# A change to a kernel

A Trainium2 kernel in Tile. Each change is traced through the code before it is run; then its result is given, and at the end why.

## The inputs

From the reference program:

~~~python
D_MODEL = 1024
BATCH = 1
SEQ = 256
DEPTH = 1
DEC_BATCH = 1
DEC_SEQ = 1024
PAST_LEN = 128
RET_HEADS = 4
RET_DK = 256
RET_DV = 256
RET_QK_W = RET_HEADS * RET_DK
RET_V_W = RET_HEADS * RET_DV
RET_CHUNK = 128
ROPE_BASE = 10000.0
POOL_WINDOWS = (2, 4, 8, 16)
POOL_GROUPS = 4
POOL_GW = 256
POOL_W = POOL_GROUPS * POOL_GW
MEM_TOKENS = 256
MEM_HEADS = 4
MEM_HD = 256
MEM_W = MEM_HEADS * MEM_HD
N_BRANCH = 3
D_FF = 2816
CONV_W = 3
EPS = 1e-6
IN_SPLITS = (RET_QK_W, 2 * RET_QK_W, 2 * RET_QK_W + RET_V_W, 2 * RET_QK_W + 2 * RET_V_W,
             2 * RET_QK_W + 2 * RET_V_W + POOL_W, 2 * RET_QK_W + 2 * RET_V_W + POOL_W + MEM_W)
IN_COLS = 2 * RET_QK_W + 2 * RET_V_W + POOL_W + MEM_W + N_BRANCH * D_MODEL
kernel_name = "hybrid_retention_pool_memory_encoder"
_drawn_inputs = setup_inputs
def setup_inputs(seed: int = 0) -> dict:
    key = jax.random.key(seed)
    ks = jax.random.split(key, 26)
    f32 = jnp.float32
    def nrm(k, shape, scale):
        return jax.random.normal(k, shape, f32) * scale
    def gain(k, shape):
        return 1.0 + 0.05 * jax.random.normal(k, shape, f32)
    decay_base = jnp.log(2.0 ** (5.0 + jnp.arange(RET_HEADS, dtype=f32)) - 1.0)
    L = DEPTH
    return {
        "x_prompt": nrm(ks[0], (BATCH, SEQ, D_MODEL), 1.0),
        "x_sample": nrm(ks[1], (DEC_BATCH, DEC_SEQ, D_MODEL), 1.0),
        "mem_prompt": nrm(ks[2], (BATCH, MEM_TOKENS, D_MODEL), 1.0),
        "mem_sample": nrm(ks[3], (DEC_BATCH, MEM_TOKENS, D_MODEL), 1.0),
        "g_mix_pre": gain(ks[4], (L, D_MODEL)),
        "g_mix_post": gain(ks[5], (L, D_MODEL)),
        "g_mem": gain(ks[6], (L, D_MODEL)),
        "w_in": nrm(ks[7], (L, D_MODEL, IN_COLS), D_MODEL ** -0.5),
        "decay_fwd": decay_base[None, :] + 0.1 * jax.random.normal(ks[8], (L, RET_HEADS), f32),
        "decay_bwd": decay_base[None, :] + 0.1 * jax.random.normal(ks[9], (L, RET_HEADS), f32),
        "ret_gn": gain(ks[10], (L, RET_V_W)),
        "w_ret_out": nrm(ks[11], (L, RET_V_W, D_MODEL), RET_V_W ** -0.5),
        "pool_w": nrm(ks[12], (L, POOL_GROUPS, POOL_GW, POOL_GW), POOL_GW ** -0.5),
        "pool_scale": gain(ks[13], (L, POOL_W)),
        "w_pool_out": nrm(ks[14], (L, POOL_W, D_MODEL), POOL_W ** -0.5),
        "w_mem_kv": nrm(ks[15], (L, D_MODEL, 2 * MEM_W), D_MODEL ** -0.5),
        "w_mem_out": nrm(ks[16], (L, MEM_W, D_MODEL), MEM_W ** -0.5),
        "w_o": nrm(ks[17], (L, D_MODEL, D_MODEL), D_MODEL ** -0.5),
        "g_ffn_pre": gain(ks[18], (L, D_MODEL)),
        "g_ffn_post": gain(ks[19], (L, D_MODEL)),
        "w_up": nrm(ks[20], (L, D_MODEL, 2 * D_FF), D_MODEL ** -0.5),
        "conv_w": nrm(ks[21], (L, CONV_W, 2 * D_FF), CONV_W ** -0.5),
        "conv_b": nrm(ks[22], (L, 2 * D_FF), 0.02),
        "w_down": nrm(ks[23], (L, D_FF, D_MODEL), D_FF ** -0.5),
    }
def setup_inputs(seed=0):
    import zlib
    import numpy as np
    out = dict(_drawn_inputs(seed))
    spreads = {}
    factors = {'g_mem': 8.0, 'conv_b': 3.553, 'ret_gn': 8.0, 'pool_scale': 8.0}
    for name, (base, spread) in spreads.items():
        noise = np.random.default_rng([zlib.crc32(name.encode()), seed]).standard_normal(out[name].shape)
        drawn = base * np.exp(spread * noise) if base else spread * noise
        out[name] = __import__('jax').numpy.asarray(drawn.astype(out[name].dtype))
    for name, factor in factors.items():
        out[name] = (out[name] * factor).astype(out[name].dtype)
    return out
~~~

## The kernel

This version passes the check below. Parts that the changes do not touch are left out, as marked.

~~~python
from contextlib import ExitStack
import concourse.bass as bass
import concourse.tile as tile
from concourse import mybir
from concourse._compat import with_exitstack
from concourse.masks import make_identity
F32 = mybir.dt.float32
F32R = mybir.dt.float32r
I32 = mybir.dt.int32
AF = mybir.ActivationFunctionType
ALU = mybir.AluOpType
AX = mybir.AxisListType
PSUM = bass.MemoryType.PSUM
DRAM = bass.MemoryType.DRAM
P = 128
D = 1024
TP = 256
TS = 1024
T = TP + TS
KC = D // P
NT = T // P
H = 4
HD = 256
MEM = 256
TM = 2 * MEM
C = 256
NCH = T // C
DFF = 2816
NF = DFF // P
# ... lines 30 to 32 left out
PAD = 16
PW = PAD + TP + PAD + TS + PAD
PCOLS = PW - 2 * PAD
SLOT = 2 * 2 * 642
PK = {}
_o = 0
for _n, _w in (("g_mix_pre", KC), ("g_mem", KC), ("g_ffn_pre", KC), ("ret_gn", KC), ("pool_scale", KC),
               ("conv_w", 2 * NF * 3), ("conv_b", 2 * NF), ("decay_fwd", H), ("decay_bwd", H)):
# ... lines 41 to 45 left out
for _n, _w in ([("ip1", 2), ("cm1j", 2), ("cmi", 2), ("j", 2)]
               + [(f"s{w}", w // 2) for w in WINDOWS] + [(f"e{w}", w // 2 - 1) for w in WINDOWS]):
    KCN[_n] = (_o, _w)
    _o += _w
KC_W = _o
class Weights:
    RAW, RING = 2, 4
    def __init__(self, nc, pool, srcs):
        self.nc, self.pool, self.srcs = nc, pool, srcs
# ... lines 55 to 60 stand in the diff
            self.nc.sync.dma_start(out=t, in_=self.srcs[self.n_load])
            self.raw[self.n_load] = t
            self.n_load += 1
    def split(self):
        if not self.can_split():
            return
        if self.n_split >= self.n_load:
            self.load()
        h = self.pool.tile([P, 1024], F32R, tag="wh", name="wh", bufs=self.RING)
        l = self.pool.tile([P, 1024], F32R, tag="wl", name="wl", bufs=self.RING)
        self.split_to(h[:], l[:])
        self.hl[self.n_split - 1] = (h, l)
# ... lines 73 to 79 stand in the diff
        self.load()
        self.split()
    def take(self, n=1):
        self.n_done = self.n_taken
        while self.n_split < self.n_taken + n:
            self.split()
        out = [self.hl.pop(self.n_taken + i) for i in range(n)]
        self.n_taken += n
        while self.n_split < self.n_taken + 2 and self.can_split():
            self.split()
        return out
    def can_split(self):
        return self.n_split < min(self.limit, self.load_limit, self.n_done + self.RING)
@with_exitstack
def encoder(ctx: ExitStack, tc: tile.TileContext, a: dict):
# ... lines 95 to 101 stand in the diff
    def slot(shape, dt=F32R):
        n = slots["n"]
        slots["n"] += 1
        pool, tag, bufs = (big, "b", 8) if n % 10 < 8 else (slots["bx"], "bx", 2)
        t = pool.tile([P, SLOT], dt, tag=tag, name=tag, bufs=bufs)
        size = 1
        for s in shape:
            size *= s
        v = t[:, 0:size]
        names = "abcd"[:len(shape)]
        if len(shape) > 1:
            v = v.rearrange(f"p ({' '.join(names)}) -> p {' '.join(names)}",
                            **{k: s for k, s in zip(names[1:], shape[1:])})
        return v
    def hilo(src, hi, lo, scale=None):
        if scale is None:
            nc.scalar.activation(hi, src, AF.Copy)
            nc.vector.tensor_tensor(out=lo, in0=src, in1=hi.bitcast(F32), op=ALU.subtract)
        else:
            nc.scalar.activation(hi, src, AF.Copy, scale=scale)
            nc.vector.scalar_tensor_tensor(out=lo, in0=src, scalar=scale, in1=hi.bitcast(F32),
                                           op0=ALU.mult, op1=ALU.subtract)
    def mm3(out, ah, al, bh, bl, first, last):
        nc.tensor.matmul(out, ah, bh, start=first, stop=False)
        nc.tensor.matmul(out, ah, bl, start=False, stop=False)
        nc.tensor.matmul(out, al, bh, start=False, stop=last)
    def rsqrt(pool, v, n, mul):
# ... lines 129 to 131 left out
        nc.vector.tensor_scalar(out=x, in0=v, scalar1=mul, scalar2=EPS, op0=ALU.mult, op1=ALU.add)
        nc.vector.tensor_scalar(out=y[:].bitcast(I32), in0=x[:].bitcast(I32), scalar1=1, scalar2=None,
                                op0=ALU.logical_shift_right)
        nc.vector.tensor_scalar(out=y[:].bitcast(I32), in0=y[:].bitcast(I32), scalar1=-1.0,
                                scalar2=float(0x5F3759DF), op0=ALU.mult, op1=ALU.add)
        for _ in range(3):
            nc.vector.tensor_tensor(out=t, in0=y[:], in1=y[:], op=ALU.mult)
            nc.vector.scalar_tensor_tensor(out=t, in0=t[:], scalar=-0.5, in1=x[:], op0=ALU.mult, op1=ALU.mult)
            nc.vector.scalar_tensor_tensor(out=y, in0=t[:], scalar=1.5, in1=y[:], op0=ALU.add, op1=ALU.mult)
        return y
    def rsqrt_act(pool, v, between=None):
# ... lines 143 to 151 left out
        nc.vector.scalar_tensor_tensor(out=y, in0=t[:], scalar=1.5, in1=y[:], op0=ALU.add, op1=ALU.mult)
        return y
    w_in = a["w_in"]
    srcs = [a["w_kv"][i] for i in range(16)]
    srcs += [w_in[40 + i] for i in range(8)]
    srcs += [w_in[16 + i] for i in range(8)]
    for h in range(H):
        srcs += [w_in[32 + 2 * h], w_in[33 + 2 * h], w_in[2 * h], w_in[2 * h + 1]]
    srcs += [w_in[8 + i] for i in range(8)]
    srcs += [w_in[24 + i] for i in range(8)]
    srcs += [w_in[48 + i] for i in range(24)]
    srcs += [a["w_mem_out"][i] for i in range(8)]
# ... lines 164 to 175 stand in the diff
    warm = const.tile([P, 1], F32, name="warm")
    nc.scalar.activation(warm, ident[:, 0:1], AF.Exp)
    pk = const.tile([P, PK_W], F32, name="pk")
    kc = const.tile([P, KC_W], F32, name="kc")
    def col(name, i=0, n=1):
        o, _ = PK[name]
        return pk[:, o + i:o + i + n]
    def kcol(name):
        o, w = KCN[name]
        return kc[:, o:o + w]
    km_d = [dram.tile([P, 2, TM], F32, name=f"km{h}") for h in range(H)]
    vm_d = [dram.tile([P, 4, HD], F32, name=f"vm{h}") for h in range(H)]
    q_d = [dram.tile([P, NCH, 2, C], F32, name=f"qd{h}") for h in range(H)]
    k_d = [dram.tile([P, NCH, 2, C], F32, name=f"kd{h}") for h in range(H)]
    v_d = [dram.tile([P, NCH, 2, HD], F32, name=f"vd{h}") for h in range(H)]
    g_d = [dram.tile([P, 2, T], F32, name=f"gd{h}") for h in range(H)]
    st_d = [dram.tile([P, 6, 2, HD], F32, name=f"std{h}") for h in range(H)]
    om_d = [dram.tile([P, 2, T], F32, name=f"omd{h}") for h in range(H)]
    yp_d = [dram.tile([P, 2, T], F32, name=f"ypd{h}") for h in range(H)]
    yr_d = [dram.tile([P, 2, T], F32, name=f"yrd{h}") for h in range(H)]
# ... lines 196 to 201 stand in the diff
        for g in list(bg) if step else ():
            try:
                next(g)
            except StopIteration:
                bg.remove(g)
    def drain():
        while bg:
            tick()
    zs = ExitStack()
    ps_mm = zs.enter_context(tc.tile_pool(name="ps_mm", bufs=4, space=PSUM))
    ps_ch = zs.enter_context(tc.tile_pool(name="ps_ch", bufs=4, space=PSUM))
    ds = ExitStack()
    dec = ds.enter_context(tc.tile_pool(name="dec", bufs=1))
# ... lines 215 to 230 left out
    p0 = ExitStack()
    s0 = p0.enter_context(tc.tile_pool(name="s0", bufs=1))
    nc.sync.dma_start(out=pk, in_=a["pk"])
    memT = []
    for c2 in range(4):
        t = s0.tile([P, 2, 2, TM], F32R, name=f"memT{c2}")
        for e in range(2):
            r = s0.tile([P, TM], F32, tag="mtr", name="mtr", bufs=4)
            nc.sync.dma_start(out=r, in_=a["memT"][:, 2 * c2 + e, :])
            if c2 == 0 and e == 0:
                ws.load()
            hilo(r[:], t[:, e, 0, :], t[:, e, 1, :], col("g_mem", 2 * c2 + e))
            memT.append(t[:, e])
            if c2 == 0 and e == 0:
                ws.split()
    mss = s0.tile([P, 4], F32, name="mss")
    mrb = s0.tile([P, TM], F32, name="mrb")
    xss = s0.tile([P, NT], F32, name="xss")
    def load_x(src, n=D, eng=nc.gpsimd):
        r = s0.tile([P, T], F32, tag="xr", name="xr", bufs=4)
        eng.dma_start(out=r[:, 0:n], in_=src)
# ... lines 252 to 265 left out
    def x_stats():
        rs = {i: load_x(a["x"][i]) for i in range(2)}
# ... lines 268 to 288 left out
        def scale(c):
# ... lines 290 to 348 left out
    with tc.tile_pool(name="st0", bufs=3) as stp:
# ... lines 350 to 370 left out
        for h in range(H):
            w2 = ws.take(2)
            for j in range(2):
                b = mmb(2, HD)
                for i in range(2):
                    ts = slice((2 * j + i) * P, (2 * j + i + 1) * P)
                    for c in range(KC):
                        wh, wl = (w[:, (c % 4) * HD:(c % 4 + 1) * HD] for w in w2[c // 4])
                        mm3(b[:, i, :], memT[c][:, 0, ts], memT[c][:, 1, ts], wh, wl, c == 0, c == KC - 1)
                o = stp.tile([P, TM], F32, tag="st", name="st")
                for i in range(2):
                    nc.scalar.activation(o[:, i * HD:(i + 1) * HD], b[:, i, :], AF.Copy,
                                         scale=mrs[:, 2 * j + i:2 * j + i + 1])
# ... lines 384 to 388 left out
    def fm_groups(wh, wl, src, groups=GROUPS):
        for o, n in groups:
            b = mmb(n)
            for c in range(KC):
                cs = slice(c * P, (c + 1) * P)
                mm3(b, wh[:, cs], wl[:, cs], src[c][:, 0, o:o + n], src[c][:, 1, o:o + n], c == 0, c == KC - 1)
            yield o, n, b
    def fm_kouter(wh, wl, src):
        bs = [mmb(n) for _, n in GROUPS]
        for c in range(KC):
            cs = slice(c * P, (c + 1) * P)
# ... lines 400 to 406 left out
    def mem_chain():
# ... lines 408 to 429 left out
        def scores(n):
# ... lines 431 to 433 left out
            for i in range(2):
                for d in range(2):
                    ts = slice(i * P, (i + 1) * P)
# ... lines 437 to 472 left out
        for _ in range(4):
# ... lines 474 to 476 left out
        while 0 not in mq:
# ... lines 478 to 515 left out
    for h in range(H):
        w2 = ws.take(2)
        for j in range(NCH):
            b = mmb(2, HD)
            for i in range(2):
                ts = slice((2 * j + i) * P, (2 * j + i + 1) * P)
                for c in range(KC):
                    wh, wl = (w[:, (c % 4) * HD:(c % 4 + 1) * HD] for w in w2[c // 4])
# ... lines 524 to 535 left out
    def pool_chain():
        pieces = ((PAD, 0, TP), (PAD + TP + PAD, TP, TS))
        for g, w in enumerate(WINDOWS):
# ... lines 539 to 544 left out
            for c in range(2):
# ... lines 546 to 548 left out
                cur, lo, hi = x, PAD - 8, PW - PAD + 7
                step = 1
                while step < w:
# ... lines 552 to 556 left out
                    else:
                        k = step // 2
                        lo, hi = lo + k, hi - k
# ... lines 560 to 600 left out
        (wh, wl), = ws.take()
# ... lines 602 to 613 left out
    def rotary_unit(dst):
        w2 = ws.take(2)
        for (o, n, b1), (_, _, b2) in zip(fm_groups(*w2[0], hT), fm_groups(*w2[1], hT)):
# ... lines 617 to 635 left out
    def state_chain(sp):
# ... lines 637 to 639 left out
        def load(n):
            if n < len(jobs):
                h, c = jobs[n]
                kr[n] = sp.tile([P, 2, C], F32, tag="k1", name="k1", bufs=2)
                vr[n] = sp.tile([P, 2, HD], F32, tag="v1", name="v1", bufs=2)
                nc.sync.dma_start(out=kr[n], in_=k_d[h][:, c])
                nc.sync.dma_start(out=vr[n], in_=v_d[h][:, c])
# ... lines 647 to 661 left out
        def product(n):
            h, c = jobs[n]
            k, (drs, v) = kt.pop(n), vt.pop(n)
            lo, hi = drs[0], drs[-1] + 1
            bs = [chb(hi - lo, HD) for _ in range(2)]
            for d in range(2):
                ds = slice(d * P, (d + 1) * P)
                for i in range(2):
                    mm3(bs[d], k[:, 0, i, ds], k[:, 1, i, ds], v[:, 0, i, lo:hi, :], v[:, 1, i, lo:hi, :],
                        i == 0, i == 1)
            for dr in drs:
                cd = cdec[:, dr * H + h:dr * H + h + 1]
                s = sp.tile([P, 2, HD], F32, tag=f"sb{c}" if dr else "sf", name="s", bufs=1 if dr else 2)
                for d in range(2):
                    b = bs[d][:, dr - lo, :]
                    if dr or c == 1:
                        nc.scalar.activation(s[:, d, :], b, AF.Copy)
                    else:
                        nc.vector.scalar_tensor_tensor(out=s[:, d, :], in0=sf[h][:, d, :], scalar=cd, in1=b,
                                                       op0=ALU.mult, op1=ALU.add)
                if dr == 0:
                    sf[h] = s
                    nc.gpsimd.dma_start(out=st_d[h][:, c - 1], in_=s[:])
                else:
                    sb[c] = s
                    if c == NCH - 1:
                        nc.gpsimd.dma_start(out=st_d[h][:, 5], in_=s[:])
                        for c2 in (NCH - 2, NCH - 3):
                            nc.vector.scalar_tensor_tensor(out=sb[c2], in0=sb[c2 + 1][:], scalar=cd, in1=sb[c2][:],
                                                           op0=ALU.mult, op1=ALU.add)
                            nc.gpsimd.dma_start(out=st_d[h][:, 3 + c2 - 2], in_=sb[c2][:])
        load(0)
        load(1)
        for _ in range(4):
# ... lines 696 to 703 left out
    with tc.tile_pool(name="rgp", bufs=1) as rp:
# ... lines 705 to 716 left out
    def ret_chain(rp):
        jobs = [(h, c) for h in range(H) for c in range(NCH)]
        raw, qkv, st, sts, yn = {}, {}, {}, {}, {}
        def sides(c):
            return ([0] if c > 1 else []) + ([1] if 0 < c < NCH - 1 else [])
        def load(n):
            if n >= len(jobs):
                return
            h, c = jobs[n]
            r = raw[n] = {}
            for nm, src in (("q", q_d[h][:, c]), ("k", k_d[h][:, c]), ("v", v_d[h][:, c])):
                r[nm] = rp.tile([P, 2, C], F32, tag=f"{nm}r", name="qkvr")
                nc.sync.dma_start(out=r[nm], in_=src)
            r["g"] = rp.tile([P, 2, C], F32, tag="gr", name="gr", bufs=3)
            nc.sync.dma_start(out=r["g"], in_=g_d[h][:, :, c * C:(c + 1) * C])
# ... lines 732 to 739 left out
        def split(n):
# ... lines 741 to 743 left out
            for nm in ("k", "q", "v"):
                q[nm] = rp.tile([P, 2, 2, C], F32R, tag=f"{nm}hl", name="qkvhl", bufs=1 if nm == "k" else 2)
# ... lines 746 to 762 left out
        def output(n):
# ... lines 764 to 766 left out
            for i in range(2):
                ts = slice(i * P, (i + 1) * P)
# ... lines 769 to 771 left out
            src = bi
            drs = sides(c)
            if drs:
                s = sts.pop(n)
                lo, hi = drs[0], drs[-1] + 1
                nc.scalar.activation(y, bi, AF.Copy)
                src = y
                for i in range(2):
                    ts = slice(i * P, (i + 1) * P)
# ... lines 781 to 790 left out
            for i in range(2):
                nc.vector.bn_stats(out=bs[:, i, :], in_=src[:, i, :])
                nc.vector.bn_aggr(out=ag[:, i, :], in_=bs[:, i, :])
            rs = rsqrt(rp, ag[:, :, 1], 2, 1.0)
            for i in range(2):
                nc.vector.tensor_scalar(out=y[:, i, :], in0=src[:, i, :], scalar1=ag[:, i, 0:1],
                                        scalar2=rs[:, i:i + 1], op0=ALU.subtract, op1=ALU.mult)
        def transp(n):
            h, c = jobs[n]
            y = yn.pop(n)
# ... lines 801 to 805 left out
            nc.vector.tensor_tensor(out=o, in0=b, in1=raw.pop(n)["g"][:], op=ALU.mult)
            nc.gpsimd.dma_start(out=yr_d[h][:, :, c * C:(c + 1) * C], in_=o[:])
        load(0)
# ... lines 809 to 812 left out
        load(1)
        yield
        for n in range(len(jobs)):
# ... lines 816 to 822 left out
            load(n + 2)
# ... lines 824 to 826 left out
    def gate_unit(m, pool, step):
        (wh, wl), = ws.take()
        for o, n, b in fm_groups(wh, wl, hT):
            gate_out(m, pool, o, n, b)
            tick(step and (n == 512 or m == 0))
    def gate_out(m, pool, o, n, b):
        y = pool.tile([P, 512], F32, tag="gate", name="gate", bufs=3) if pool else stile(n)
        nc.scalar.activation(y[:, 0:n], b, AF.Sigmoid)
        nc.gpsimd.dma_start(out=gate_d[m][:, o:o + n], in_=y[:, 0:n])
    rs_ = ExitStack()
    rp = rs_.enter_context(tc.tile_pool(name="rtp", bufs=1))
    bg.append(ret_chain(rp))
    m = 0
    while bg:
        gate_unit(m, rp, True)
# ... lines 842 to 848 stand in the diff
    acc = [accp.tile([P, T], F32, name=f"acc{i}") for i in range(KC)]
    def xtile():
        return op.tile([P, D], F32, tag="x", name="x", bufs=3)
    def stile(n):
        if n == 512:
            return op.tile([P, 512], F32, tag="h2s", name="h2s", bufs=2)
        return op.tile([P, 256], F32, tag="gate256", name="gate256")
    def load_branch(src, cs):
        out = []
        for c in cs:
            s = slot([2, T])
            for o in (0, T // 2):
                r = xtile()
                nc.sync.dma_start(out=r[:, 0:T // 2], in_=src[c // 2][:, c % 2, o:o + T // 2])
                hilo(r[:, 0:T // 2], s[:, 0, o:o + T // 2], s[:, 1, o:o + T // 2])
            out.append(s)
        return out
    def load_wo(n):
        out = []
        while ws.n_split < wo_at:
            ws.split()
        for _ in range(n):
            s = slot([2, D])
            if ws.n_split >= ws.n_load:
                ws.load()
            ws.split_to(s[:, 0, :], s[:, 1, :])
            out.append(s)
        return out
    def gain(src):
        t = op.tile([P, D], F32, tag="gpost", name="gpost")
        nc.sync.dma_start(out=t, in_=src.to_broadcast([P, D]))
# ... lines 880 to 882 left out
    for c in range(2, KC):
        nc.sync.dma_start(out=acc[c], in_=om_d[c // 2][:, c % 2, :])
    while m < 23:
        gate_unit(m, None, False)
        m += 1
    (wh, wl), = ws.take()
    groups = fm_kouter(wh, wl, hT)
    for c in range(2, KC):
        s = slot([2, T])
        hilo(acc[c][:], s[:, 0, :], s[:, 1, :])
        nxt.append(s)
    for o, n, b in groups:
        gate_out(23, None, o, n, b)
        ws.tick()
    zs.close()
    ps_f = ctx.enter_context(tc.tile_pool(name="ps_f", bufs=8, space=PSUM))
    ps_mm = ps_f
    def merge(br, m, o, n, b, gt):
        if br == 2:
            nc.vector.tensor_tensor(out=acc[m][:, o:o + n], in0=b, in1=gt[:, 0:n], op=ALU.mult)
        else:
            nc.vector.tensor_tensor(out=gt[:, 0:n], in0=b, in1=gt[:, 0:n], op=ALU.mult)
            nc.vector.tensor_tensor(out=acc[m][:, o:o + n], in0=acc[m][:, o:o + n], in1=gt[:, 0:n], op=ALU.add)
    def load_gate(br, m, o, n):
        gt = stile(n)
        nc.sync.dma_start(out=gt[:, 0:n], in_=gate_d[br * 8 + m][:, o:o + n])
        return gt
    for bi, (br, _) in enumerate(branches):
        bT = nxt
        for m in range(KC):
            (wh, wl), = ws.take()
            if m in (0, KC - 1):
                gts = [load_gate(br, m, o, n) for o, n in GROUPS]
                groups = fm_kouter(wh, wl, bT)
                if m:
                    if br:
                        nxt += load_branch(branches[bi + 1][1], range(2, KC))
                    else:
                        wo += load_wo(KC - 4)
                        late = list(zip(groups, gts))
                        groups = ()
                for (o, n, b), gt in zip(groups, gts):
                    merge(br, m, o, n, b, gt)
                    ws.tick()
            else:
                gts = [load_gate(br, m, *GROUPS[0]), None, load_gate(br, m, *GROUPS[2])]
                for i, (o, n, b) in enumerate(fm_groups(wh, wl, bT)):
                    if i == 0:
                        gts[1] = load_gate(br, m, *GROUPS[1])
                    merge(br, m, o, n, b, gts[i])
                    ws.tick()
            if m == KC - 3:
                if br:
                    nxt = load_branch(branches[bi + 1][1], range(2))
                else:
                    wo = load_wo(2)
# ... lines 939 to 945 stand in the diff
        ss = op.tile([P, 3], F32, tag="ss", name="ss", bufs=2)
        for i in range(2):
            nc.vector.tensor_tensor(out=u[:, i * 512:(i + 1) * 512], in0=bs[i], in1=gpost[:, i * 512:(i + 1) * 512],
                                    op=ALU.mult)
            nc.scalar.activation(bs[i], bs[i], AF.Square, scale=D ** -0.5, accum_out=ss[:, i:i + 1])
        yield
        nc.vector.scalar_tensor_tensor(out=ss[:, 0:1], in0=ss[:, 0:1], scalar=EPS, in1=ss[:, 1:2],
                                       op0=ALU.add, op1=ALU.add)
        rs = rsqrt_act(op, ss[:, 0:1])
        yield
        nc.vector.scalar_tensor_tensor(out=x, in0=u[:], scalar=rs[:, 0:1], in1=x[:], op0=ALU.mult, op1=ALU.add)
        nc.gpsimd.dma_start(out=x2_d[t][:], in_=x[:])
        yield
        nc.scalar.activation(v, x[:], AF.Square, scale=D ** -0.5, accum_out=ss[:, 2:3])
        yield
        nc.vector.tensor_scalar(out=ss[:, 2:3], in0=ss[:, 2:3], scalar1=EPS, scalar2=None, op0=ALU.add)
        r2 = rsqrt_act(op, ss[:, 2:3])
        yield
        nc.vector.tensor_scalar(out=v, in0=x[:], scalar1=r2[:, 0:1], scalar2=None, op0=ALU.mult)
        yield
        yield
        for hf in range(2):
            b = fbank()[:].rearrange("p (a b) -> p a b", b=P)
            for i in range(4):
                c = 4 * hf + i
                nc.tensor.transpose(b[:, i, :], v[:, c * P:(c + 1) * P], ident[:])
            s = op.tile([P, 4, P], F32, tag="h2s", name="h2s", bufs=2)
# ... lines 973 to 990 stand in the diff
    def acc_split(n):
        if n < len(order):
            t, c = order[n]
            l = lh[n] = lp.tile([P, 2, P], F32R, tag="lh", name="lh", bufs=LA + 1)
            hilo(acc[c][:, t * P:(t + 1) * P], l[:, 0, :], l[:, 1, :])
    def step():
        for g in list(bg):
            try:
                next(g)
            except StopIteration:
                bg.remove(g)
    def late_merge(i):
        (o, n, b), gt = late[i]
        merge(0, KC - 1, o, n, b, gt)
# ... lines 1005 to 1012 stand in the diff
        acc_split(n + LA)
        l = lh.pop(n)
        for i in range(2):
            cs = slice(i * 512, (i + 1) * 512)
            mm3(bs[i], l[:, 0, :], l[:, 1, :], wo[c][:, 0, cs], wo[c][:, 1, cs], c == 0, c == KC - 1)
        step()
        if c == KC - 2:
            x = xtile()
            nc.sync.dma_start(out=x, in_=a["x"][t])
        if t == 0:
            if c in (0, 1):
                late_merge(c + 1)
# ... lines 1025 to 1067 stand in the diff
    def last_gain(i, hf, b, res):
        cs = slice(hf * 512, (hf + 1) * 512)
        nc.vector.tensor_tensor(out=res[i][:, cs], in0=b, in1=gpost2[0][:, cs], op=ALU.mult)
    def close_tile(t, res, rs, x):
        for h in range(2):
            cs = slice(h * 512, (h + 1) * 512)
            nc.vector.scalar_tensor_tensor(out=res[:, cs], in0=res[:, cs], scalar=rs, in1=x[:, cs],
                                           op0=ALU.mult, op1=ALU.add)
            (nc.sync if h == 0 else nc.scalar if t == NT - 1 else nc.gpsimd).dma_start(out=a["out"][t][:, cs], in_=res[:, cs])
    def load_x2(t):
        x = xtile()
        nc.sync.dma_start(out=x, in_=x2_d[t][:])
        return x
    def close_first(res, ss):
        yield
        nc.vector.tensor_tensor(out=ss[:, 0, :], in0=ss[:, 0, :], in1=ss[:, 1, :], op=ALU.add)
        rs = rsqrt(fp, ss[:, 0, :], 5, 1.0)
        xs = {0: load_x2(0)}
        yield
        for i in range(5):
            if i < 4:
# ... lines 1089 to 1143 stand in the diff
            mm3(bs[i], gl[:, 0, ts], gl[:, 1, ts], w[0][:, cs], w[1][:, cs], k == 0, k == NF - 1)
        for n in range(2 * NF):
            if n == NF:
                for i in range(5):
                    last_half(i, 0, bs[i], res, ss)
                    last_gain(i, 0, bs[i], res)
                bs = [fbank()[:] for _ in range(5)]
            if n % 2 == 0 and n < last:
# ... lines 1152 to 1178 stand in the diff
            else:
                v = ss[:, 0, i:i + 1]
                nc.vector.scalar_tensor_tensor(out=v, in0=v, scalar=EPS, in1=ss[:, 1, i:i + 1],
                                               op0=ALU.add, op1=ALU.add)
                rs = rsqrt_act(fp, v, lambda: last_gain(i, 1, bs[i], res))
                close_tile(5 + i, res[i], rs[:, 0:1], xs.pop(0))
                if i + 3 < 5:
                    xs.append(load_x2(5 + i + 3))
        if hb == 0:
            bg.append(close_first(res, ss))
# ... lines 1189 to 1195 left out
def _prepare(i, np):
# ... lines 1197 to 1202 left out
    fm = lambda v: v.reshape(-1, P).T
    cw = i["conv_w"][0]
    pk = np.concatenate([
        fm(i["g_mix_pre"][0]), fm(i["g_mem"][0]), fm(i["g_ffn_pre"][0]), fm(i["ret_gn"][0]), fm(i["pool_scale"][0]),
        cw.reshape(3, 2 * NF, P).transpose(2, 1, 0).reshape(P, -1), fm(i["conv_b"][0]),
        np.broadcast_to(i["decay_fwd"][0], (P, H)), np.broadcast_to(i["decay_bwd"][0], (P, H))], 1)
    up = _unit_fm(i["w_up"][0], np)
    dn = i["w_down"][0].reshape(NF // 2, 2, P, 2, 512).transpose(3, 0, 2, 1, 4).reshape(NF, P, 1024)
    d = {
        "x": x.reshape(NT, P, D),
        "xT": x.T.reshape(KC, P, T).transpose(1, 0, 2),
        "mem": mem.reshape(4, P, D).transpose(1, 0, 2),
        "memT": mem.T.reshape(KC, P, TM).transpose(1, 0, 2),
        "w_in": np.concatenate([_unit_fm(w_in[:, :2048], np), _unit_tm(w_in[:, 2048:3072], np),
                                _unit_fm(w_in[:, 3072:], np)], 0),
        "w_kv": np.concatenate([_unit_fm(kv[:, :D], np), _unit_tm(kv[:, D:], np)], 0),
# ... lines 1219 to 1221 left out
        "w_o": i["w_o"][0].reshape(KC, P, D),
        "w_up": up,
# ... lines 1224 to 1226 left out
        "g_mix_post": i["g_mix_post"].reshape(1, D),
# ... lines 1228 to 1230 left out
    pos = np.concatenate([p, p + P], 1)
# ... lines 1232 to 1260 left out
~~~

## The check

Each version is built for the chip and then run in the instruction-level simulator with its race detector on. The run must end, and the outputs must be finite and agree with the reference within bounds. A version can fail by a data race, a semaphore race, a deadlock, NaN or inf, wrong values, a read of memory that it has not written, or a refusal by the build. The simulator fills memory that was never written with NaN and refuses most reads of bytes that still belong to an earlier tile. Tile gives a tile its slot at its first write; tiles of one tag take their slots in the order in which the code first writes them, while other ready work may be reordered; a deadlock over slots is found when the kernel is built.

## Change 1, to the kernel above

~~~diff
--- before.py
+++ after.py
@@ -55,6 +55,7 @@
         self.raw, self.hl = {}, {}
         self.n_load = self.n_split = self.n_taken = self.n_done = 0
         self.limit = self.load_limit = len(srcs)
+        self.shared = False
     def load(self):
         if self.n_load < self.load_limit and self.n_load < self.n_split + self.RAW:
             t = self.pool.tile([P, 1024], F32, tag="wr", name="wr", bufs=self.RAW)
@@ -73,7 +74,8 @@
     def split_to(self, h, l):
         r = self.raw.pop(self.n_split)
         self.nc.scalar.activation(h, r[:], AF.Copy)
-        self.nc.vector.tensor_tensor(out=l, in0=r[:], in1=h.bitcast(F32), op=ALU.subtract)
+        eng = self.nc.gpsimd if self.shared and self.n_split % 2 else self.nc.vector
+        eng.tensor_tensor(out=l, in0=r[:], in1=h.bitcast(F32), op=ALU.subtract)
         self.n_split += 1
         self.load()
     def tick(self):
@@ -95,7 +97,7 @@
     nc = tc.nc
     const = ctx.enter_context(tc.tile_pool(name="const", bufs=1))
     dram = ctx.enter_context(tc.tile_pool(name="scratch", bufs=1, space=DRAM))
-    wpool = ctx.enter_context(tc.tile_pool(name="w", bufs=1))
+    wpool = ctx.enter_context(tc.tile_pool(name="w", bufs=1, side="right"))
     big = ctx.enter_context(tc.tile_pool(name="big", bufs=1))
     ctx.enter_context(tc.manual_schedule())
     slots = {"n": 0, "bx": None}
@@ -164,12 +166,13 @@
     srcs += [a["w_pool_out"][i] for i in range(8)]
     srcs += [a["w_ret_out"][i] for i in range(8)]
     srcs += [a["w_o"][i] for i in range(8)]
+    for p in range(NF):
+        srcs += [a["w_up"][p], a["w_up"][NF + p]]
+    down_at = len(srcs)
     for _ in range(2):
-        for p in range(NF):
-            srcs += [a["w_up"][p], a["w_up"][NF + p]]
         srcs += [a["w_down"][i] for i in range(NF)]
     ws = Weights(nc, wpool, srcs)
-    wo_at = len(srcs) - 2 * 3 * NF - KC
+    wo_at = len(srcs) - 4 * NF - KC
     ws.limit = wo_at
     ident = const.tile([P, P], F32, name="ident")
     make_identity(nc, ident[:])
@@ -196,6 +199,7 @@
     gate_d = [dram.tile([P, T], F32, name=f"gtd{i}") for i in range(24)]
     x2_d = [dram.tile([P, D], F32, name=f"x2d{i}") for i in range(NT)]
     h2_d = dram.tile([P, KC, T], F32, name="h2d")
+    fg_d = [dram.tile([P, T], F32, name=f"fgd{i}") for i in range(NF)]
     bg = []
     def tick(step=True):
         ws.tick()
@@ -842,7 +846,9 @@
         m += 1
     rs_.close()
     ds.close()
-    slots["bx"] = ctx.enter_context(tc.tile_pool(name="bx", bufs=1))
+    rights = ExitStack()
+    slots["bx"] = rights.enter_context(tc.tile_pool(name="bx", bufs=1, side="right"))
+    lp = rights.enter_context(tc.tile_pool(name="lhs", bufs=1, side="right"))
     op = ctx.enter_context(tc.tile_pool(name="outp", bufs=1))
     accs = ExitStack()
     accp = accs.enter_context(tc.tile_pool(name="acc", bufs=1))
@@ -939,7 +945,6 @@
                     gpost = gain(a["g_mix_post"])
     def fbank():
         return ps_f.tile([P, 512], F32, tag="mm", name="f")
-    lp = accs.enter_context(tc.tile_pool(name="lhs", bufs=1))
     def finish(t, bs, x):
         u = xtile()
         v = xtile()
@@ -973,18 +978,6 @@
             nc.scalar.activation(s, b, AF.Copy)
             nc.gpsimd.dma_start(out=h2_d[:, 4 * hf:4 * hf + 4, t * P:(t + 1) * P], in_=s[:])
             yield
-    def h2_raw(c, base, r):
-        w = min(642, T - base)
-        nc.sync.dma_start(out=r[:, 0:w], in_=h2_d[:, c, base:base + w])
-        return r[:, 0:w], w
-    def h2_split(c, raw):
-        r, w = raw
-        if c % 2 == 0:
-            hx.append(slot([2, 2, 642]))
-        s = hx[c // 2]
-        hilo(r, s[:, c % 2, 0, 0:w], s[:, c % 2, 1, 0:w], col("g_ffn_pre", c))
-    def wraw():
-        return wpool.tile([P, 1024], F32, tag="wr", name="wr", bufs=Weights.RAW)
     LA = 3
     order = [(t, c) for t in range(NT) for c in range(KC)]
     lh = {}
@@ -1005,8 +998,19 @@
     late_merge(0)
     for n in range(LA):
         acc_split(n)
-    hx = []
-    raw = {}
+    hps = ExitStack()
+    hp_p = None
+    h2p = None
+    def h2_prompt():
+        t = hp_p.tile([P, KC, 2, TP], F32R, name="h2p")
+        for k in range(2):
+            r = hp_p.tile([P, D], F32, tag="hr", name="hr", bufs=3)
+            rv = r[:].rearrange("p (a b) -> p a b", b=TP)
+            nc.sync.dma_start(out=rv, in_=h2_d[:, 4 * k:4 * k + 4, 0:TP])
+            for i in range(4):
+                c = 4 * k + i
+                hilo(rv[:, i, :], t[:, c, 0, :], t[:, c, 1, :], col("g_ffn_pre", c))
+        return t
     for n, (t, c) in enumerate(order):
         if c == 0:
             bs = [fbank()[:] for _ in range(2)]
@@ -1025,43 +1029,233 @@
             elif c in (2, 3):
                 wo += load_wo(1)
             elif c == 4:
-                ws.limit = len(srcs)
+                ws.limit = down_at
                 ws.n_taken = ws.n_done = ws.n_split
                 ws.load_limit = ws.n_split + 4
         if t > 1 and c == 2:
             ws.tick()
         if c == KC - 1:
             bg.append(finish(t, bs, x))
-        pos = (t - 7) * KC + c
-        sched = {6: 0, 8: 1, 10: 2, 12: 3, 18: 4, 19: 5, 21: 6, 22: 7}
-        if pos in (4, 5):
-            raw[pos - 4] = h2_raw(pos - 4, 0, wraw())
-        if pos in sched:
-            k = sched[pos]
-            h2_split(k, raw.pop(k))
-            if k + 2 < KC:
-                raw[k + 2] = h2_raw(k + 2, 0, wraw())
-    ws.load_limit = len(srcs)
-    accs.close()
-    fp = ctx.enter_context(tc.tile_pool(name="ffn", bufs=1))
+        if (t, c) == (NT - 1, KC - LA - 1):
+            accs.close()
+            hp_p = hps.enter_context(tc.tile_pool(name="hp", bufs=1, reuse_waits="tile"))
+            h2p = h2_prompt()
+    ws.load_limit = down_at
+    ws.shared = True
+    rights.close()
+    hcs = ExitStack()
+    hc = hcs.enter_context(tc.tile_pool(name="hc", bufs=1, side="right", reuse_waits="tile"))
+    HS = TS // 2
+    TERMS = ("B11", "T2", "B21", "T1", "T3", "B22", "T4")
+    hcx = {}
+    def h2_slots():
+        ts = [big.tile([P, SLOT], F32R, tag="b", name="b", bufs=8) for _ in range(8)]
+        tx = hc.tile([P, 16, HS], F32R, name="hc")
+        for j, nm in enumerate(TERMS):
+            for c in range(KC // 2):
+                for w in range(2):
+                    i = 8 * j + 2 * c + w
+                    hcx[nm, c, w] = ts[i // 5][:, (i % 5) * HS:(i % 5 + 1) * HS] if i < 40 else tx[:, i - 40, :]
+    def h2_terms():
+        lo, hi = slice(0, HS), slice(HS, TS)
+        h2_slots()
+        rs = {}
+        def load(c):
+            r = rs[c] = hp_p.tile([P, D], F32, tag="hr", name="hr", bufs=3)
+            nc.sync.dma_start(out=r, in_=h2_d[:, c, TP:T])
+        def put(nm, c, src):
+            hilo(src, hcx[nm, c, 0], hcx[nm, c, 1])
+        load(0)
+        load(4)
+        yield
+        for c in range(4):
+            for k in (c, c + 4):
+                nc.scalar.activation(rs[k], rs[k][:], AF.Copy, scale=col("g_ffn_pre", k))
+            r1, r2 = rs.pop(c), rs.pop(c + 4)
+            if c < 3:
+                load(c + 1)
+            yield
+            put("B11", c, r1[:, lo])
+            put("B21", c, r2[:, lo])
+            put("B22", c, r2[:, hi])
+            yield
+            yield
+            for o, x, y in ((r1[:, lo], r1[:, hi], r1[:, lo]), (r1[:, hi], r2[:, hi], r1[:, hi]),
+                            (r2[:, hi], r2[:, hi], r1[:, lo]), (r2[:, lo], r2[:, lo], r2[:, hi])):
+                nc.gpsimd.tensor_tensor(out=o, in0=x, in1=y, op=ALU.subtract)
+            yield
+            put("T1", c, r1[:, lo])
+            put("T3", c, r1[:, hi])
+            yield
+            put("T2", c, r2[:, hi])
+            put("T4", c, r2[:, lo])
+            if c < 3:
+                load(c + 5)
+            yield
+    bg.append(h2_terms())
+    def taps(z, src, n, i):
+        nc.vector.scalar_tensor_tensor(out=z[:, 1:n], in0=src[:, 0:n - 1], scalar=col("conv_w", i),
+                                       in1=z[:, 1:n], op0=ALU.mult, op1=ALU.add)
+        nc.vector.scalar_tensor_tensor(out=z[:, 0:n - 1], in0=src[:, 1:n], scalar=col("conv_w", i + 2),
+                                       in1=z[:, 0:n - 1], op0=ALU.mult, op1=ALU.add)
+    def centre(z, src, u, m):
+        nc.scalar.activation(z, src, AF.Identity, scale=col("conv_w", 3 * (u * NF + m) + 1),
+                             bias=col("conv_b", u * NF + m))
+    for m in range(NF):
+        w2 = ws.take(2)
+        zz = []
+        for u in range(2):
+            b = fbank()[:, 0:TP]
+            wh, wl = w2[u]
+            for c in range(KC):
+                cs = slice(c * P, (c + 1) * P)
+                mm3(b, wh[:, cs], wl[:, cs], h2p[:, c, 0, :], h2p[:, c, 1, :], c == 0, c == KC - 1)
+            z = hp_p.tile([P, TP], F32, tag=f"zp{u}", name="zp", bufs=2)
+            centre(z, b, u, m)
+            taps(z, b, TP, 3 * (u * NF + m))
+            zz.append(z)
+            ws.tick()
+            step()
+        nc.scalar.activation(zz[0], zz[0][:], AF.Gelu_apprx_tanh)
+        nc.gpsimd.tensor_tensor(out=zz[0], in0=zz[0][:], in1=zz[1][:], op=ALU.mult)
+        nc.gpsimd.dma_start(out=fg_d[m][:, 0:TP], in_=zz[0][:])
+    while bg:
+        step()
+    ws.shared = False
+    hps.close()
+    ups = ExitStack()
+    up = ups.enter_context(tc.tile_pool(name="up", bufs=1, reuse_waits="tile"))
+    qraw, qu = {}, {}
+    def quad_load(q):
+        if q < NF:
+            pool, tag = (wpool, "wr") if q % 2 == 0 else (up, "wr2")
+            qraw[q] = [pool.tile([P, 1024], F32, tag=tag, name=tag, bufs=2) for _ in range(2)]
+            for r, i in zip(qraw[q], (q, NF + q)):
+                nc.sync.dma_start(out=r, in_=a["w_up"][i])
+    def unit(src):
+        h = wpool.tile([P, 1024], F32R, tag="wh", name="wh", bufs=Weights.RING)
+        l = wpool.tile([P, 1024], F32R, tag="wl", name="wl", bufs=Weights.RING)
+        hilo(src, h[:], l[:])
+        return h, l
+    def half(h, l, k):
+        return h[:, k * 512:(k + 1) * 512], l[:, k * 512:(k + 1) * 512]
+    def quad_first(q):
+        if q >= NF:
+            return
+        r0, r1 = qraw[q]
+        h, l = unit(r0[:])
+        t = op.tile([P, 2, 512], F32R, tag="x", name="u4", bufs=3)
+        hilo(r1[:, 512:], t[:, 0, :], t[:, 1, :])
+        qu[q] = {"A11": half(h, l, 0), "A12": half(h, l, 1), "A22": (t[:, 0, :], t[:, 1, :])}
+    def quad_sums(q):
+        if q >= NF:
+            return
+        r0, r1 = qraw[q]
+        for o, x, y, f in ((r0[:, 0:512], r0[:, 0:512], r1[:, 0:512], ALU.subtract),
+                           (r1[:, 0:512], r1[:, 0:512], r1[:, 512:], ALU.add),
+                           (r1[:, 512:], r1[:, 512:], r0[:, 0:512], ALU.subtract),
+                           (r0[:, 512:], r0[:, 512:], r1[:, 512:], ALU.subtract)):
+            nc.gpsimd.tensor_tensor(out=o, in0=x, in1=y, op=f)
+    def quad_s12(q):
+        if q < NF:
+            h, l = unit(qraw[q][1][:])
+            qu[q].update(S1=half(h, l, 0), S2=half(h, l, 1))
+    def quad_s34(q):
+        if q < NF:
+            h, l = unit(qraw.pop(q)[0][:])
+            qu[q].update(S3=half(h, l, 0), S4=half(h, l, 1))
+    def product(b, w, nm, first, last):
+        for c in range(4):
+            cs = slice(c * P, (c + 1) * P)
+            for k, (x, y) in enumerate(((0, 0), (0, 1), (1, 0))):
+                nc.tensor.matmul(b, w[x][:, cs], hcx[nm, c, y], start=first and c == k == 0,
+                                 stop=last and c == 3 and k == 2, skip_group_check=True)
+    def uz():
+        return up.tile([P, TS], F32, tag="uz", name="uz", bufs=4)
+    def post(q, ug, uv):
+        zg = uz()
+        centre(zg, ug[:], 0, q)
+        taps(zg, ug, TS, 3 * q)
+        yield
+        nc.scalar.activation(zg, zg[:], AF.Gelu_apprx_tanh)
+        yield
+        zv = uz()
+        centre(zv, uv[:], 1, q)
+        yield
+        taps(zv, uv, TS, 3 * (NF + q))
+        yield
+        nc.gpsimd.tensor_tensor(out=zg, in0=zg[:], in1=zv[:], op=ALU.mult)
+        nc.gpsimd.dma_start(out=fg_d[q][:, TP:T], in_=zg[:])
+    def add(o, x, y):
+        nc.vector.tensor_tensor(out=o, in0=x, in1=y, op=ALU.add)
+    halves = (0, 640)
+    gsl = {}
+    def g_load(hb, k):
+        n = min(4, NF - 4 * k)
+        t = big.tile([P, SLOT], F32, tag="b", name="b", bufs=8)
+        for i in range(n):
+            v = t[:, i * 640:(i + 1) * 640]
+            nc.sync.dma_start(out=v, in_=fg_d[4 * k + i][:, halves[hb]:halves[hb] + 640])
+            gsl[hb, 4 * k + i] = v
+    quad_load(0)
+    quad_first(0)
+    quad_sums(0)
+    quad_s12(0)
+    quad_s34(0)
+    quad_load(1)
+    for q in range(NF):
+        u = qu.pop(q)
+        ba, bb, bc, bd = (fbank()[:] for _ in range(4))
+        final = q == NF - 1
+        if final:
+            ws.n_taken = ws.n_done = ws.n_split = ws.n_load = down_at
+            ws.load_limit = len(srcs)
+            ws.limit = down_at + 1
+        def room(n):
+            if final:
+                ws.limit = down_at + n
+                ws.tick()
+        product(ba, u["A11"], "B11", True, True)
+        us = up.tile([P, HS], F32, tag="us", name="us", bufs=2)
+        nc.scalar.activation(us, ba, AF.Copy)
+        quad_first(q + 1)
+        step()
+        product(bb, u["S2"], "T2", True, True)
+        add(us[:], bb, us[:])
+        quad_sums(q + 1)
+        step()
+        product(ba, u["A12"], "B21", False, True)
+        ug, uv = uz(), uz()
+        nc.scalar.activation(ug[:, 0:HS], ba, AF.Copy)
+        room(2)
+        step()
+        product(bc, u["S1"], "T1", True, True)
+        v = up.tile([P, HS], F32, tag="uv", name="uv", bufs=2)
+        add(v[:], bc, us[:])
+        quad_s12(q + 1)
+        room(3)
+        step()
+        product(bd, u["S3"], "T3", True, True)
+        add(uv[:, HS:TS], bd, v[:])
+        if final:
+            g_load(0, 0)
+        step()
+        product(bc, u["S4"], "B22", False, True)
+        add(ug[:, HS:TS], bc, us[:])
+        quad_s34(q + 1)
+        quad_load(q + 2)
+        room(4)
+        step()
+        product(bd, u["A22"], "T4", False, True)
+        add(uv[:, 0:HS], bd, us[:])
+        bg.append(post(q, ug, uv))
+    ws.limit = len(srcs)
+    while bg:
+        step()
+    ups.close()
+    hcs.close()
+    fp = ctx.enter_context(tc.tile_pool(name="ffn", bufs=1, reuse_waits="tile"))
     gpost2 = []
-    halves = (
-        (0, 0, ((0, 256, 0, 256), (256, 386, 256, 384))),
-        (638, 640, ((639, 322, 640, 320), (958, 322, 960, 320))),
-    )
-    def conv(b, s, n, o, m, u, first, last):
-        z = fp.tile([P, 384], F32, tag=f"z{u}", name="z", bufs=2)
-        wi = 3 * (u * NF + m)
-        ce = o - s
-        nc.scalar.activation(z[:, 0:n], b[:, ce:ce + n], AF.Identity, scale=col("conv_w", wi + 1),
-                             bias=col("conv_b", u * NF + m))
-        l = 1 if first else 0
-        nc.vector.scalar_tensor_tensor(out=z[:, l:n], in0=b[:, ce + l - 1:ce + n - 1], scalar=col("conv_w", wi),
-                                       in1=z[:, l:n], op0=ALU.mult, op1=ALU.add)
-        r = n - 1 if last else n
-        nc.vector.scalar_tensor_tensor(out=z[:, 0:r], in0=b[:, ce + 1:ce + 1 + r], scalar=col("conv_w", wi + 2),
-                                       in1=z[:, 0:r], op0=ALU.mult, op1=ALU.add)
-        return z
     def last_half(i, hf, b, res, ss):
         j = op.tile([P, 512], F32, tag="h2s", name="junk", bufs=2)
         nc.scalar.activation(j, b, AF.Square, scale=D ** -0.5, accum_out=ss[:, hf, i:i + 1])
@@ -1089,55 +1283,29 @@
                 xs[i + 1] = load_x2(i + 1)
             close_tile(i, res[i], rs[:, i:i + 1], xs.pop(i))
             yield
-    for hb, (base, tok0, groups) in enumerate(halves):
-        gs, gls = [], {}
+    NS = (NF + 3) // 4
+    loaded = {0: 1, 1: 0}
+    for hb in range(2):
+        gls = {}
         last = 2 * NF - (8 if hb else 0)
         def g_split(n):
             if n >= 2 * NF:
                 return
             if n < last:
                 g = fp.tile([P, 2, 640], F32R, tag="gl", name="gl", bufs=3)[:]
-            elif n % 2 == 0:
-                gls["pair"] = slot([2, 2, 640])
-                g = gls["pair"][:, 0]
             else:
-                g = gls["pair"][:, 1]
-            hilo(gs[n % NF], g[:, 0, :], g[:, 1, :])
+                g = fp.tile([P, 2, 640], F32R, tag="gh", name="gh", bufs=8)[:]
+            hilo(gsl[hb, n % NF], g[:, 0, :], g[:, 1, :])
             gls[n] = g
-        for m in range(NF):
-            if m % 4 == 0:
-                gt = slot([min(4, NF - m), 640], F32)
-            gs.append(gt[:, m % 4, :])
-            w2 = ws.take(2)
-            if m == NF - 1:
-                for k in range(2):
-                    g_split(k)
-            for s, wd, o, n in groups:
-                zz = []
-                for u in range(2):
-                    b = fbank()
-                    wh, wl = w2[u]
-                    so = s - base
-                    for c in range(KC):
-                        cs = slice(c * P, (c + 1) * P)
-                        x = hx[c // 2][:, c % 2]
-                        mm3(b[:, 0:wd], wh[:, cs], wl[:, cs], x[:, 0, so:so + wd], x[:, 1, so:so + wd],
-                            c == 0, c == KC - 1)
-                    zz.append(conv(b, s, n, o, m, u, o in (0, TP), o + n in (TP, T)))
-                    ws.tick()
-                nc.scalar.activation(zz[0][:, 0:n], zz[0][:, 0:n], AF.Gelu_apprx_tanh)
-                nc.vector.tensor_tensor(out=gs[m][:, o - tok0:o - tok0 + n], in0=zz[0][:, 0:n],
-                                        in1=zz[1][:, 0:n], op=ALU.mult)
-                step()
-        while bg:
-            step()
+        for k in range(2):
+            g_split(k)
         if hb == 0:
             gpost2.append(gain(a["g_ffn_post"]))
         ss = fp.tile([P, 2, 5], F32, tag="fss", name="fss", bufs=2)
         res = [fp.tile([P, D], F32, tag=f"res{i}", name="res") for i in range(5)]
         bs = [fbank()[:] for _ in range(5)]
         held = []
-        def product(i, n, w):
+        def partial(i, n, w):
             k, gl = n % NF, gls[n]
             ts = slice(i * P, (i + 1) * P)
             cs = slice((k % 2) * 512, (k % 2 + 1) * 512)
@@ -1152,27 +1320,26 @@
                 w, = ws.take()
             elif n == last:
                 held_w = ws.take((2 * NF - last) // 2)
+            while loaded[hb] < NS and loaded[hb] <= n // 4 + 1:
+                g_load(hb, loaded[hb])
+                loaded[hb] += 1
+            if hb == 0 and n > NF and n % 4 == 2 and loaded[1] < 2:
+                g_load(1, loaded[1])
+                loaded[1] += 1
             g_split(n + 2)
             if n < last:
                 for i in range(5):
-                    product(i, n, w)
+                    partial(i, n, w)
                 del gls[n]
             else:
                 held.append((n, held_w[(n - last) // 2]))
             ws.tick()
-            if hb == 0 and n >= 24 and n % 2 == 0:
-                k = (n - 24) // 2
-                if k == 0:
-                    hx = []
-                if 1 <= k <= KC:
-                    h2_split(k - 1, raw.pop(k - 1))
-                if k < KC:
-                    raw[k] = h2_raw(k, halves[1][0], xtile())
+            step()
         if hb:
             xs = [load_x2(5 + i) for i in range(3)]
         for i in range(5):
             for n, w in held:
-                product(i, n, w)
+                partial(i, n, w)
             last_half(i, 1, bs[i], res, ss)
             if not hb:
                 last_gain(i, 1, bs[i], res)
~~~

### Trace

1. Hunks in order.
- `Weights`: `shared` flag. `split_to` sends odd splits to `gpsimd` while it is set.
- `wpool` moves to `side="right"`.
- `srcs`: up units are listed once, then two rounds of down units. `down_at` is added and `wo_at` recomputed.
- `fg_d` is 22 DRAM tiles [P, T].
- `bx` and `lhs` go into `rights`, on the right side.
- `h2_raw`, `h2_split` and `wraw` are removed. `h2_prompt` is added over pool `hp` (tags h2p, hr, zp0, zp1).
- In the output loop, `accs.close()` and `h2_prompt()` run at (9, 4).
- New pool `hc`; `h2_terms` fills `hcx`; a prompt up phase writes `fg_d[m][:, 0:TP]`.
- New pool `up`; a seven-product scheme uses banks ba..bd and tags wr2, us, uv, uz.
- The down phase drops its up loop. It loads g through `g_load` into tag `b`, and held splits take tag `gh` with 8 buffers in pool `ffn`.

2. Stream positions. `srcs` before the up units ends with the 8 w_o units. The total is now that + 44 + 44. `wo_at = len(srcs) - 4*NF - KC` subtracts 88 + 8, giving the first w_o unit. `down_at` is that + 8 + 44. At t == 0, c == 4, `n_taken = n_done = n_split` stands after the 8 w_o units, and the 22 trips of `ws.take(2)` use exactly 44 units. At the last q, all four counters are set to `down_at`. With `hl` keyed by `n_split - 1` and nothing unsplit left in `raw`, the down units start with matching keys. This closes.

3. Are the in-place weight sums in the right order? With A11, A12 the halves of r0 and A21, A22 those of r1: `r0lo = A11-A21` (S3), `r1lo = A21+A22` (S1), `r1hi = A22-S3 = A21+A22-A11` (S2), `r0hi = A12-S2` (S4). A11, A12 and A22 are split by `quad_first` before `quad_sums`. `quad_s12` reads r1 and `quad_s34` reads r0, and the names agree.

4. Token terms. `r1lo = B12-B11` (T1), `r1hi = B22-B12` (T3), `r2hi = B22-T1` (T2), `r2lo = B21-T2` (T4 with opposite sign). B11, B21 and B22 are split first. All 56 entries are filled: i < 40 goes to 8 slots of five 512-wide parts (2560 ≤ 2568), and 40..55 to the 16 parts of `tx`.

5. Recombination.
- us = A11·B11, then + S2·T2.
- Gate low = A11·B11 + A12·B21, correct.
- v = us + S1·T1, and value high = v + S3·T3, correct.
- Gate high = us + (S1·T1 + S4·B22), correct.
- Value low = us + S3·T3 + A22·(B21-T2), correct for the sign in step 4.

6. Does resuming ba, bc and bd with start false accumulate? The Trainium skill's PSUM page says that the bits stay set until a later first_mm covers that bank, and that a synchronised read in the middle is allowed. Each bank here is one [P, 512] fp32 tile, 2048 B, and no other group begins in it between its two products. The `activation(us, ba)` read and the later write of ba touch the same tile, so Tile orders them. Closed.

7. Conv edges. The prompt uses n = 256 and the sample n = 1024, each taken as a whole sequence. `z[:,1:n]` takes src[0:n-1] with tap 0, and `z[:,0:n-1]` takes src[1:n] with tap 2. The missing neighbours at both ends act as zeros, as `first` and `last` did.

8. GpSimd operands: `r[:]`, `h.bitcast(F32)`, `l`, the zz products, the zg product in `post` and both sets of sums all lie in SBUF. None is in PSUM.

9. Is `accs.close()` at (9, 4) too early? n = 76, and `acc_split(79)`, the last one, is issued earlier in that same trip. The late merges ended at t = 0. `h2_d[..., 0:TP]` comes from the finish generators of t = 0 and 1, long drained.

10. g loads: slots of 4×640 = 2560 columns. `g_load(0,0)` comes in the last q, while `hcx` still occupies all 8 `b` tiles. That new `b` tile is the ninth and replaces ts[0], columns i = 0..4: B11 c 0, 1 and the first half of c 2. B11's last reader is the first product of this q, already issued. The second g tile replaces ts[1] and is loaded in the down phase after all products. No cycle appears.

11. Does space hold as the phases change? Bytes per partition, for pools open throughout:
- w: wr 2×4096 + wh 4×4096 + wl 4×4096 = 40960.
- big: 8×2568×4 = 82176.
- outp: x 3×4096, h2s 2×2048, gate256 1024, gpost 4096 = 21504.
- const, only what is visible: ident 512, pk 224×4 = 896, kc 34×4 = 136, warm 4 = 1548.
Together 146188, leaving out small or unseen tiles.

12. Output phase: bx 20544, lhs 4×1024 = 4096, acc 8×5120 = 40960, so 65600 and in all 211788. The SBUF page of the Trainium skill gives about 208 KiB usable on trn2, 212992 B. It fits with little to spare, as in the passing kernel.

13. Prompt phase: hp = 16384 + 3×4096 + 4×1024 = 32768, plus hc 16×512×4 = 32768, so 65536. That fits. Up phase: wr2 8192 + uz 16384 + us 4096 + uv 4096 = 32768, plus hc, again 65536.

14. Down phase: hp, up, hc, bx, lhs and acc are all closed. Pool `ffn` holds:
- gl: 3×2×640×4 = 15360.
- gh: 8×5120 = 40960.
- res: 5×4096 = 20480.
- fss: 2×40 = 80.
That is 76880, plus small rsqrt tiles. 146188 + 76880 = 223068 B, against 212992: over by 10076 B.

15. Can anything lower this? The removed code put held splits into `slot([2, 2, 640])`, so four pairs shared the `b`/`bx` slots already counted. Its ffn was z 6144 + gl 15360 + res 20480 + 80 = 42064, plus bx 20544 = 62608, below 65600. Now the 8 halves have storage of their own, while `big` keeps all 8 slots through `ctx`. No printed line closes `w`, `big` or `outp` before `ffn` opens. With hb = 1, `last = 44 - 8 = 36`, so the `gh` branch really is traced, n = 36..43. The side of a pool does not change the sum. Unseen constants only add.

16. Weighing. The algebra, PSUM accumulation, counters and slot turnover hold where printed. The certain obstacle is pool `ffn`: about 218 KiB per partition is requested where about 208 KiB exists. It would be met when pools get their addresses, before any simulation. The forecast is a refusal for lack of space. The remaining doubt is whether the builder's limit really is the 208 KiB figure.

Verdict before the run: the build refuses it (chance of passing: 14 in 100).

### Result

The version was refused by the build.

~~~text
ValueError: Not enough space for pool "ffn" with 75.375 kb per partition, max_allocated=0 in MemoryType.SB. There was 64.84375 kb per partition left
  Pool allocated at kernel.py:1257
  line 1424, in kernel: encoder(tc, a)
~~~

## Trying a fix

Steps 14 and 15 found it: pool "ffn" asks 75.375 kb where 64.84375 kb is left, 10784 B short; `gh` holds 40960 B. Its pairs belong in tag `b`. Separately, `h2_terms` loads `TP:T` before `finish(9)` issues its writes to `h2_d`; it has to wait.

~~~diff
--- before.py
+++ after.py
@@ -1059,4 +1059,6 @@
     def h2_terms():
         lo, hi = slice(0, HS), slice(HS, TS)
+        while len(bg) > 1:
+            yield
         h2_slots()
         rs = {}
@@ -1294,6 +1296,10 @@
             if n < last:
                 g = fp.tile([P, 2, 640], F32R, tag="gl", name="gl", bufs=3)[:]
+            elif n % 2 == 0:
+                pair = big.tile([P, SLOT], F32R, tag="b", name="b", bufs=8)
+                gls["pair"] = pair[:, 0:4 * 640].rearrange("p (a b c) -> p a b c", b=2, c=640)
+                g = gls["pair"][:, 0]
             else:
-                g = fp.tile([P, 2, 640], F32R, tag="gh", name="gh", bufs=8)[:]
+                g = gls["pair"][:, 1]
             hilo(gsl[hb, n % NF], g[:, 0, :], g[:, 1, :])
             gls[n] = g
~~~

`ffn` falls to 36224 B against 66400 B. In the second half the first two pairs follow g tiles 4 and 5 of the first half, the last two follow g tiles 0 and 1 of the second, read for the last time by n = 29. The wait puts the `h2_d` loads after all `finish` writes, and `while bg` still drains the terms. The new phases have never been simulated, so a further hidden fault is the main risk. Chance of passing: 72 in 100.

The patched version passed the check.

The run confirms that everything fits and that the check finds no further fault; the patched version was not run on a chip. The patch cures both faults. The `while len(bg) > 1:` hunk was not tested alone, so its need is read from the code. It moves the first `h2_terms` loads behind `finish(9)`, to one round beyond its last write; they read its columns too, so they could not rightly have come before that write. Draining `bg` before `bg.append(h2_terms())` would also mend the order.

## Why change 1 failed

All pools open at one time must fit together in a partition. The rule comes from the message, and the SBUF page's figure of about 208 KiB usable agrees with it. Before the change the held splits lived in `slot([2, 2, 640])`, inside storage that was already counted.

The printed code also shows a fault of order, though no run reported it: a load from a DRAM tile sees only the writes issued before it in program order. Tile can make a load wait for an earlier write, not for one that the code issues later. Before the change, `while bg:` with `step()` emptied `bg` ahead of the loads of the second half's columns.

On a chip. The build refuses this version, so no program exists and nothing reaches a chip.

The trace in hindsight. The forecast was right, and steps 14 and 15 decided it. The visible sum for the pools open throughout, 146188 B, leaves about 66,800 B of about 208 KiB, against 66400 B in the message, so a few hundred bytes at most are in tiles that the sum left out, small or unseen. The overrun of 10076 B counted printed tiles only; the message gives 10784 B. Step 16's doubt about the limit is settled: 146188 + 66400 = 212588, which with the tiles left out is about 208 KiB. The trace named no second fault, but the printed code has one, which the refusal hid. `finish(9)` is put into `bg` after the last `step()` of the output loop, and `h2_terms()` behind it. The first `step()` of the prompt phase would therefore issue `load(0)` and `load(4)` while `finish(9)` is eight rounds short of its last write. Step 9 checked this order only for the columns `0:TP`, and step 4 did not ask when the loads are issued.

To carry over. When a change moves tiles from a shared slot tag into a pool of their own, multiply the new tag's tile bytes by `bufs` and add every pool still open at that point, including the one whose slots used to hold them.
